# A change to a kernel

A Trainium2 kernel in Tile. Each change is traced through the code before it is run; then its result is given, and at the end why.

## The inputs

From the reference program:

~~~python
D_MODEL = 1024
BATCH = 1
SEQ = 2048
DEPTH = 2
DEC_BATCH = 1
DEC_SEQ = 64
PAST_LEN = 256
CHUNK = 64
HEAD_DIM = 64
N_HEADS_A = 16
N_KV_A = 2
WINDOW_A = 128
PAST_CHUNKS_A = WINDOW_A // CHUNK
N_HEADS_B = 16
PAST_CHUNKS_B = 8
REL_CLIP_B = 128
T5_BUCKETS = 32
T5_MAX_DIST = 128
WIDTH_A = N_HEADS_A * HEAD_DIM
WIDTH_B = N_HEADS_B * HEAD_DIM
IN_A = 2 * WIDTH_A + 2 * N_KV_A * HEAD_DIM
IN_B = 2 * WIDTH_B + 2 * N_HEADS_B * HEAD_DIM
EPS = 1e-6
NEG_INF = -1e30
kernel_name = 'hybrid_streaming_swa_sink_chunkband_step'
_drawn_inputs = setup_inputs
def setup_inputs(seed: int = 0) -> dict:
    key = jax.random.key(seed)
    ks = jax.random.split(key, 20)
    f32 = jnp.float32
    la = min(WINDOW_A, PAST_LEN)
    lb = min(PAST_CHUNKS_B * CHUNK, PAST_LEN)
    nrm = lambda k, shape, s=1.0: (jax.random.normal(k, shape, f32) * s).astype(f32)
    return {
        'x_prompt': nrm(ks[0], (BATCH, SEQ, D_MODEL)),
        'x_sample': nrm(ks[1], (DEC_BATCH, DEC_SEQ, D_MODEL)),
        'cache_k_a': nrm(ks[2], (DEC_BATCH, la, N_KV_A, HEAD_DIM)),
        'cache_v_a': nrm(ks[3], (DEC_BATCH, la, N_KV_A, HEAD_DIM)),
        'cache_k_b': nrm(ks[4], (DEC_BATCH, lb, N_HEADS_B, HEAD_DIM)),
        'cache_v_b': nrm(ks[5], (DEC_BATCH, lb, N_HEADS_B, HEAD_DIM)),
        't5_table': nrm(ks[6], (T5_BUCKETS, N_HEADS_A), 0.3),
        'norm_a': 1.0 + nrm(ks[7], (D_MODEL,), 0.02),
        'w_in_a': nrm(ks[8], (D_MODEL, IN_A), D_MODEL ** -0.5),
        'q_norm_a': 1.0 + nrm(ks[9], (HEAD_DIM,), 0.02),
        'k_norm_a': 1.0 + nrm(ks[10], (HEAD_DIM,), 0.02),
        'sinks_a': nrm(ks[11], (N_HEADS_A,), 0.5),
        'w_out_a': nrm(ks[12], (WIDTH_A, D_MODEL), WIDTH_A ** -0.5),
        'norm_b': 1.0 + nrm(ks[13], (D_MODEL,), 0.02),
        'w_in_b': nrm(ks[14], (D_MODEL, IN_B), D_MODEL ** -0.5),
        'q_norm_b': 1.0 + nrm(ks[15], (HEAD_DIM,), 0.02),
        'k_norm_b': 1.0 + nrm(ks[16], (HEAD_DIM,), 0.02),
        'rel_bias_b': nrm(ks[17], (N_HEADS_B, 2 * REL_CLIP_B + 1), 0.3),
        'w_out_b': nrm(ks[18], (WIDTH_B, D_MODEL), WIDTH_B ** -0.5),
    }
def setup_inputs(seed=0):
    import zlib
    import numpy as np
    out = dict(_drawn_inputs(seed))
    spreads = {}
    factors = {'t5_table': 2.804,
     'norm_a': 2.834,
     'q_norm_a': 8.0,
     'sinks_a': 64.0,
     'norm_b': 2.726,
     'q_norm_b': 8.0,
     'rel_bias_b': 4.377}
    for name, (base, spread) in spreads.items():
        noise = np.random.default_rng([zlib.crc32(name.encode()), seed]).standard_normal(out[name].shape)
        drawn = base * np.exp(spread * noise) if base else spread * noise
        out[name] = __import__('jax').numpy.asarray(drawn.astype(out[name].dtype))
    for name, factor in factors.items():
        out[name] = (out[name] * factor).astype(out[name].dtype)
    return out
~~~

## The kernel

This version passes the check below. Parts that the changes do not touch are left out, as marked.

~~~python
import math
from contextlib import ExitStack
import concourse.bass as bass
import concourse.tile as tile
from concourse import mybir
from concourse.masks import make_identity
from concourse._compat import with_exitstack
F32 = mybir.dt.float32
F32R = mybir.dt.float32r
AF = mybir.ActivationFunctionType
ALU = mybir.AluOpType
AX = mybir.AxisListType
P = 128
D = 1024
KC = 8
SEQ = 2048
TS = 64
TOK = SEQ + TS
UT = 256
NU = SEQ // UT
NT = SEQ // P
NO = 8
OT = TOK // NO
HD = 64
CA = 128
CB = 256
EPS = 1e-6
BIG = 1e30
VL = 383
WB = 3
XB = 3
XR = 5
XN = 7
EARLY = 3
MORE = 4.7
WN = 15
WP = 5
AVG_A = 5.02
AL, AP_ = 0.7, 4
BL, BP_ = 1.8, 4
FR = 0.6
KEEP = [1, 1] + [0] * (NU - 1)
PACE_B = 2.45
PACE_S = 2.9
# ... lines 45 to 50 stand in the diff
    tc: tile.TileContext,
    x0: bass.AP,
    x0_rows: bass.AP,
    w_kv_a: bass.AP,
    w_qg_a: bass.AP,
    w_o_a: bass.AP,
    w_in_b: bass.AP,
    w_o_b: bass.AP,
    norms: bass.AP,
    qk_gain: bass.AP,
    k_gain_row: bass.AP,
    sinks: bass.AP,
    t5_table: bass.AP,
    t5_onehot: bass.AP,
    rel_rev: bass.AP,
    ckt_a: bass.AP,
    cv_a: bass.AP,
    ckt_b: bass.AP,
    cv_b: bass.AP,
# ... lines 70 to 75 stand in the diff
    vb_p: bass.AP,
    ka_s: bass.AP,
    va_s: bass.AP,
    kb_s: bass.AP,
    vb_s: bass.AP,
):
# ... lines 82 to 87 stand in the diff
    def const(shape, name, dt=F32):
# ... lines 89 to 95 stand in the diff
    scores_pool = [None]
    psum_a = psum_b = lambda tag, cols, bufs: psum(tag, cols, bufs, scores_pool[0])
    load = nc.sync.dma_start
    store = nc.sync.dma_start
    ident = const([P, P], "ident")
    make_identity(nc, ident)
    ones = const([P, 2], "ones")
    nc.vector.memset(ones, 1.0)
    mhalf = const([P, 16], "mhalf")
    nc.vector.memset(mhalf, -0.5)
    epst = const([P, 2], "epst")
    nc.vector.memset(epst, EPS)
    gain = const([P, 2, KC], "gain")
    load(gain, norms)
    qkg = const([P, 4], "qkg")
    qsc = const([P, 2], "qsc")
    ksc = const([P, 2], "ksc")
    kgr = const([P, 2, 2 * HD], "kgr")
# ... lines 114 to 116 left out
    held = {}
# ... lines 118 to 136 left out
    def bias_vectors_a():
        oh = held["oh"]
        ps = psum("tp", 512, 1)
        nc.tensor.matmul(ps[:16, :VL], tab[:32, :16], oh[:32, :VL], start=True, stop=True)
        held["va"] = va = t("row", [P, VL], 2)
        nc.vector.tensor_scalar(va[:16, :VL], ps[:16, :VL], -1.0, 1.0, op0=ALU.mult, op1=ALU.mult)
    def bias_vectors_b():
        held["vb"] = vb = t("res", [P, 2 * OT], 2)
        vr = t("res", [P, 2 * OT], 2)
        load(vr[:16, :257], rel_rev)
        nc.vector.memset(vb[:16, 0:127], 0.0)
        nc.vector.tensor_scalar(
            vb[:16, 127:383], vr[:16, 0:256], vr[:16, 0:1], -1.0, op0=ALU.subtract, op1=ALU.mult
        )
    def keep(layer):
        store(vec[layer], held[("va", "vb")[layer]][:16, :VL])
    def spread(layer, q):
        for h in range(4 * q, 4 * q + 4):
            row = t("row", [P, VL], 2)
            ld = load(row, vec[layer, h].partition_broadcast(P))
            st = store(skew[layer, h], row)
# ... lines 158 to 164 stand in the diff
            near = b
        else:
            b = BT[:, 640 * (head % 3) : 640 * (head % 3) + 640]
            near = b[:, 384:640]
            if head < 3:
                nc.gpsimd.memset(b[:, 0:384], 0.0)
        src = skew[layer, head, 0, 127:128]
        load(near, bass.AP(tensor=src.tensor, offset=src.offset, ap=[[VL - 1, P], [1, 256]]))
        nc.gpsimd.memset(near[0:64, 192:256], BIG)
        if layer == 0 or head < 3:
            nc.gpsimd.memset(b[64:128, 0:64], BIG)
        return b
    def spread_first():
        row = t("ph", [P, 6, 256], 2, F32R).bitcast(F32).rearrange("p a b -> p (a b)")[:, : 4 * VL]
        src = vec[0, 0]
        ld = load(
            row.rearrange("p (h v) -> p h v", v=VL),
            bass.AP(tensor=src.tensor, offset=src.offset, ap=[[0, P], [VL, 4], [1, VL]]),
# ... lines 183 to 187 left out
        load(b, bass.AP(tensor=src.tensor, offset=src.offset, ap=[[VL - 1, P], [P * VL, 4], [1, 256]]))
# ... lines 189 to 191 left out
    def copy_caches(i):
        dst, src, n = (
# ... lines 194 to 200 left out
    og = [dr.tile([P, KC, TOK], F32, tag=n, name=n) for n in ("oga", "ogb")]
    x1 = dr.tile([P, KC, TOK], F32, tag="x1", name="x1")
    xs = dr.tile([P, 2 * KC * TOK], F32, tag="xsa", name="xsa")
    xo = dr.tile([P, 4 * NU + 1, 8 * P], F32, tag="xo", name="xo")
    class Item:
        pass
    class Background:
        def __init__(self):
            self.queue, self.anchors, self.cost, self.lazy = [], {}, 0.0, False
        def put(self, cost, fn, urgent=False, lazy=False):
            it = Item()
            it.fn, it.cost, it.urgent = fn, cost, urgent
            if urgent:
                self.queue.insert(sum(q.urgent for q in self.queue), it)
            else:
                self.queue.append(it)
            self.cost += cost
            if not (self.lazy or lazy):
                self.run(it)
            return it
# ... lines 221 to 223 left out
        def run(self, it):
            if it.fn is None:
                return
            fn, it.fn = it.fn, None
            self.queue.remove(it)
            self.cost -= it.cost
            traced = nc.cur_bb.bb.instructions
            start = len(traced)
            fn()
            for x in traced[start:]:
                a = self.anchors.get(x.engine)
                if a is not None and self.lazy:
                    tc.add_manual_dep(
                        x, a.name,
                        mybir.DependencyInfo(mybir.DependencyClass.NoSync, mybir.DependencyReason.DATA),
                        reason="background",
                    )
        def drain(self, budget):
            while self.queue and budget > 0:
                budget -= self.queue[0].cost
                self.run(self.queue[0])
# ... lines 245 to 251 stand in the diff
            for c in range(KC // J):
                chunks.append((src[c // 2, :, J * (c % 2) : J * (c % 2 + 1), :], C, J, J * c))
        spare = 3 if len(specs) > 1 else 0
        def fetch():
            c = len(raws)
            if c < len(chunks):
                src, C, J, _ = chunks[c]
                if spare and c % 2 and c > WB:
                    raw = t("p", [P, 640], 3)[:, :512]
                else:
                    raw = t("wraw", [P, 512], WB)
                rv = raw.rearrange("p (k c) -> p k c", k=J)
                held["w"] = load(rv, src).ins
                raws.append(rv)
        def split(i, w):
# ... lines 267 to 272 stand in the diff
                    nc.scalar.copy(wh, rv)
                    nc.vector.tensor_tensor(wl, rv, wh.bitcast(F32), op=ALU.subtract)
                else:
                    for j in range(J):
                        s = gain[:, g, k0 + j : k0 + j + 1]
                        r = nc.scalar.activation(wh[:, j, :], rv[:, j, :], AF.Identity, scale=s)
                        if C == 256:
                            held["wh"] = r.ins
                        nc.vector.scalar_tensor_tensor(
                            wl[:, j, :], rv[:, j, :], s, wh[:, j, :].bitcast(F32),
                            op0=ALU.mult, op1=ALU.subtract,
                        )
                fetch()
            return fn
        ws, todo = [], []
        for i, (_, C, J, k0) in enumerate(chunks):
            if k0 == 0:
                ws.append([])
            w = Item()
            todo.append((i, w))
            for j in range(J):
                ws[-1].append((w, j))
        def emit(m=len(chunks)):
            while len(raws) < min(WB + spare, len(chunks)):
                fetch()
            for _ in range(min(m, len(todo))):
                i, w = todo.pop(0)
                w.item = bg.put(0.66, split(i, w), lazy=filler.n > 0)
        return ws, fetch, emit
    def weights_of(w, k):
# ... lines 303 to 308 stand in the diff
        v = xx[:, : 4 * T].rearrange("p (e k s) -> p e k s", e=2, k=2)
        return v[:, 0], v[:, 1]
    def load_act(src, o, T, squares=False, joint=False, lead=None, cache=None, cached=False):
        x = Item()
        x.parts, x.items, x.squares, x.sum = [], [], [], []
        raws = []
        def kept(c):
            return cache[:, o * 2 * KC + 4 * c * T : o * 2 * KC + 4 * (c + 1) * T]
        if cached:
            for c in range(4):
                xx = t("xx", [P, 4 * OT], XN, F32R)
                held["last"] = load(xx[:, : 4 * T].bitcast(F32), kept(c)).ins
                x.parts.append(parts_of(xx, T, joint))
            return x
        def fetch():
            c = len(raws)
            if c < 4:
                raw = t("xraw", [P, 2 * OT], XR)
                rv = raw[:, : 2 * T].rearrange("p (k s) -> p k s", k=2)
                held["last"] = load(rv, src[:, 2 * c : 2 * c + 2, o : o + T]).ins
                raws.append(rv)
        def split(c):
            def fn():
                if len(raws) <= c:
                    bg.run(x.squares[c - XB])
                rv = raws[c]
                xx = t("xx", [P, 4 * OT], XN, F32R)
                xh, xl = parts = parts_of(xx, T, joint)
                if joint:
                    nc.scalar.copy(xh[:, :, :T], rv)
                    nc.gpsimd.tensor_tensor(xh[:, :, T:], rv, xh[:, :, :T].bitcast(F32), op=ALU.subtract)
                else:
                    nc.scalar.copy(xh, rv)
                    nc.gpsimd.tensor_tensor(xl, rv, xh.bitcast(F32), op=ALU.subtract)
                x.parts.append(parts)
                if cache is not None:
                    store(kept(c), xx[:, : 4 * T].bitcast(F32))
                if not squares:
                    fetch()
            return fn
        def square(c):
            def fn():
                s2 = t("res", [P, 2 * OT], 2)[:, : 2 * T].rearrange("p (k s) -> p k s", k=2)
                sq = nc.scalar.activation(s2, raws[c], AF.Square)
                if lead is not None and c > 0:
                    behind(sq.ins, held["wh"])
                part = t("ev", [P, 256], 4)[:, : 2 * T if joint else T]
                nc.vector.tensor_tensor(part[:, :T], s2[:, 0], s2[:, 1], op=ALU.add)
                if x.sum:
                    nc.vector.tensor_tensor(x.sum[0][:, :T], x.sum[0][:, :T], part[:, :T], op=ALU.add)
                else:
                    x.sum.append(part)
                if joint and c == 3:
                    nc.vector.tensor_copy(x.sum[0][:, T:], x.sum[0][:, :T])
                fetch()
            return fn
        for _ in range(XB):
# ... lines 366 to 385 left out
    def add_squares(half, m, o, rv):
        s2 = [t("pa", [P, 384], 4)[:, :OT] for _ in range(2)]
        for k in range(2):
            nc.scalar.activation(s2[k], rv[:, k], AF.Square)
        def fn():
            if half or m == 3:
                nc.vector.tensor_tensor(s2[0], s2[0], s2[1], op=ALU.add)
            cut = (o // UT + 1) * UT
            for t0, t1 in ((o, cut), (cut, o + OT)):
                a, b = (s2[k][:, t0 - o : t1 - o] for k in range(2))
                acc = sums_of(t0, t1 - t0)
                if half or m == 3:
                    b = acc
                nc.vector.tensor_tensor(acc, a, b, op=ALU.add)
                if half == 1 and m == 3 and t0 == SEQ:
                    nc.vector.tensor_copy(sums_of(TOK, TS), sums_of(SEQ, TS))
        return fn
    def scales_of(t0, t1):
        ps = psum("o", 512, 1)
# ... lines 405 to 413 left out
    def token_scales(layer, unit, x, ps):
# ... lines 415 to 418 left out
        _, T, tiles = unit
# ... lines 420 to 433 left out
    def row_scales(unit):
        _, T, tiles = unit
        w = len(tiles)
        tt = tiles[0][0]
        acc = t("ms", [P, 4])
        for i, (_, t0, n) in enumerate(tiles):
            r0 = (tt + i) * P
            for h in range(2):
                raw = t("xraw", [P, 2 * OT], XR)
                for d in range(0, P, n):
                    load(raw[d : d + n, 0:512], x0_rows[r0 : r0 + n, 512 * h : 512 * h + 512])
                s2 = t("res", [P, 2 * OT], 2)
# ... lines 446 to 454 left out
    def project_b(e, n, xc, w, res):
        ps = psum("pj", 512, 2)
        for k in range(KC):
            wh, wl = weights_of(w, k)
# ... lines 459 to 466 left out
            else:
                xh, xl = (a[:, k % 4] for a in xc.op["A%d%d" % (e + 1, k // 4 + 1)])
# ... lines 469 to 477 left out
    def operand(xx):
        v = xx[:, : 8 * P].rearrange("p (e k s) -> p e k s", e=2, k=4)
        return v[:, 0], v[:, 1]
    def load_b(unit, hp):
        u, T, tiles = unit
        x = Item()
        x.op, x.items = {}, []
        def cached(n, i):
            xx = t("xx", [P, 4 * OT], XN, F32R)
# ... lines 487 to 492 left out
        if T == TS:
# ... lines 494 to 496 left out
            raw = t("xraw", [P, 2 * OT], XR)[:, :512].rearrange("p (k s) -> p k s", k=8)
            held["last"] = load(raw, x1[:, :, SEQ:TOK]).ins
            def fn():
                xx = t("xx", [P, 4 * OT], XN, F32R)
                x.joint = v = xx[:, : 8 * P].rearrange("p (k s) -> p k s", k=8)
                split(xx, v[:, :, :TS], v[:, :, TS:], raw, 4 * NU)
# ... lines 503 to 505 left out
        raw = {}
# ... lines 507 to 512 left out
        def part(n, src):
            def fn():
                xx = t("xx", [P, 4 * OT], XN, F32R)
                xh, xl = operand(xx)
                split(xx, xh, xl, raw[src], 4 * u + SLOT[n])
                x.op[n] = xh, xl
# ... lines 519 to 526 left out
    def project(tile_, xc, w, C, res, ps=None):
        tt, t0, n = tile_
        ps = ps or psum("pj", 512, 2)
        for k in range(KC):
            wh, wl = weights_of(w, k)
            xh, xl = xc.parts[k // 2]
# ... lines 533 to 539 left out
            else:
                xh, xl = (a[:, k % 2, t0 : t0 + n] for a in (xh, xl))
# ... lines 542 to 549 left out
    def evacuate(layer, tt, n, ps, C, G, b=None):
# ... lines 551 to 561 left out
        for dst, src in pieces:
# ... lines 563 to 569 left out
    def head_norm(n, src, whole=False):
        H = src.shape[1] // HD
        f = []
        def squares_whole():
            sq = t("sq", [P, 256], 2)
# ... lines 575 to 580 left out
        def squares():
            sq = t("sq", [P, 256], 2)
# ... lines 583 to 591 left out
        def scale():
            fv = f[0][:n, :H]
            sv = src.rearrange("p (h d) -> p h d", d=HD)
            nc.vector.tensor_tensor(sv, sv, fv.unsqueeze(2).to_broadcast([n, H, HD]), op=ALU.mult)
        return [bg.put(0.15 * H, squares_whole if whole else squares, True), bg.put(0.1 * H, scale, True)]
    def gate(n, g):
        def fn():
            W = g.shape[1]
            e = t("sq", [P, 256], 2)
            nc.scalar.activation(e[:n, :W], g, AF.Tanh, scale=0.5)
            nc.vector.scalar_tensor_tensor(g, e[:n, :W], 1.0, g, op0=ALU.add, op1=ALU.mult)
        return [bg.put(0.3, fn)]
    def split_v(n, src, vt):
        sv = src.rearrange("p (h d) -> p h d", d=HD)
        nc.scalar.copy(vt[:n, :, 0:HD], sv)
        nc.gpsimd.tensor_tensor(vt[:n, :, HD:P], sv, vt[:n, :, 0:HD].bitcast(F32), op=ALU.subtract)
    def store_kv(layer, n, kn, v, kdst, vdst):
        def fn():
            ko = t("sq", [P, 256], 2)[:, : 2 * HD]
            nc.gpsimd.tensor_tensor(ko[:n], kn, kgr[:n, layer, :], op=ALU.mult)
# ... lines 612 to 622 stand in the diff
            held["VB"] = t("VT", [P, NT, 2 * HD], 1), t("VS", [P, 3, 2 * HD], 1)
        return held["VB"]
    def split_to(dst_hi, dst_lo, src, scale=None):
        if scale is None:
            a = nc.scalar.copy(dst_hi, src)
            b = nc.vector.tensor_tensor(dst_lo, src, dst_hi.bitcast(F32), op=ALU.subtract)
        else:
            a = nc.scalar.activation(dst_hi, src, AF.Identity, scale=scale)
            b = nc.vector.scalar_tensor_tensor(
                dst_lo, src, scale, dst_hi.bitcast(F32), op0=ALU.mult, op1=ALU.subtract
            )
        return a, b
    def load_cache(ktsrc, vsrc, C, both):
        st = t("res", [P, 2 * OT], 2)
        raw, r2, rv = st[:, 0:256], st[:, 128:256], st[:, 256:512]
        load(raw[:, :C], ktsrc)
        if both:
            split_to(KSA[0:64, 0:C], KSA[64:128, 0:C], raw[0:64, :C])
            split_to(KSB[64:128, 0:C], KSB[0:64, 0:C], raw[64:128, :C])
        else:
            load(r2[0:64, :C], ktsrc[64:128, :])
            split_to(KSA[0:64, 0:C], KSA[64:128, 0:C], raw[0:64, :C])
            split_to(KSB[0:64, 0:C], KSB[64:128, 0:C], r2[0:64, :C])
        rvv = rv[:, : C].rearrange("p (c h d) -> p c h d", h=2, d=HD)
        load(rvv, vsrc)
        nt = C // P
        if both:
            nc.scalar.copy(value_tiles()[1][:, :nt], rvv.rearrange("p c h d -> p c (h d)"))
            return
        for c in range(nt):
            split_to(VS[:, c, :, 0:HD], VS[:, c, :, HD:P], rvv[:, c])
    def transpose(out, in_):
# ... lines 655 to 661 stand in the diff
    for q in Q2:
        zero(q[64:128])
    def low_queries():
        turn[0] += 1
        return Q2[turn[0] % 2]
    class Filler:
        def __init__(self):
            self.jobs, self.n, self.gen, self.done, self.total = [], -1, None, 0.0, 0.0
            self.attending = False
        def add(self, prefetch, weights, gen, early=True):
            j = Item()
            j.prefetch, j.weights, j.gen, j.early = prefetch, weights, gen, early
            self.jobs.append(j)
        def step(self):
            if self.gen is None:
# ... lines 677 to 699 left out
            if not self.attending:
                bg.drain(FR * c)
            return True
        def to(self, mark):
            while self.done < mark - 0.01 and self.step():
                pass
    filler = Filler()
    finished = {}
    def layer_a():
        items = []
        st = Item()
        st.w, st.x, st.bias, st.emit = {}, {}, {}, {}
        def add_unit(qd, place, unit):
# ... lines 713 to 719 left out
            def prefetch():
# ... lines 721 to 731 left out
            def weights(*m):
# ... lines 733 to 738 left out
            def take_kv(it, ps):
                tt, t0, n = it.tile
                last = u == NU
# ... lines 742 to 754 left out
            def both(gens):
                left, c = list(gens), [0.0] * len(gens)
# ... lines 757 to 764 left out
            def first():
# ... lines 766 to 783 left out
            def gen():
# ... lines 785 to 823 left out
        def keys(it):
# ... lines 825 to 827 left out
            tp = psum_a("sa", 512, 4)[:, :n]
# ... lines 829 to 841 left out
        def turned(it, done):
            tp = psum("tp", 512, 1)
# ... lines 844 to 870 left out
        def lows(it):
# ... lines 872 to 879 left out
        def scores(it):
# ... lines 881 to 891 left out
            K = (KA, KB)[kv]
            if u == NU:
                K = (KSA, KSB)[kv]
# ... lines 895 to 904 left out
            for h in range(4):
                if h % 2 == 0:
                    S = psum_a("sa", 512, 4)
# ... lines 908 to 952 left out
        def outputs(it):
# ... lines 954 to 956 left out
            O = psum("o", 512, 1)
# ... lines 958 to 995 left out
    def gate_t(GT, n):
        J = GT.shape[1]
        gt = t("gt", [P, 256], 1)
# ... lines 999 to 1001 left out
    def finish_pairs(Ov, gtv, n, dst):
        J = gtv.shape[1]
        o1 = t("o1", [P, 256])
# ... lines 1005 to 1011 left out
    def layer_b():
        its = []
        st = Item()
        st.w, st.x, st.bias, st.emit = {}, {}, {}, {}
        def add_unit(hp, unit):
# ... lines 1017 to 1020 left out
            last = u == NU
            cols = slice(2 * hp * HD, (2 * hp + 2) * HD)
            def prefetch():
# ... lines 1024 to 1027 left out
            def weights(*m):
# ... lines 1029 to 1035 left out
            def take_vg(e, v, g):
                tt, _, n = tiles[e]
# ... lines 1038 to 1041 left out
            def keep_kv(e, v):
                tt, _, n = tiles[e]
# ... lines 1044 to 1049 left out
            def gen():
# ... lines 1051 to 1056 left out
                gt = t("pb", [P, 256], 6).rearrange("p (e d) -> p e d", e=2)
# ... lines 1058 to 1072 left out
        def queries(it):
# ... lines 1074 to 1079 left out
            tp = psum("tp", 512, 1)
# ... lines 1081 to 1095 left out
            def low(hh, rows):
                def fn():
                    nc.vector.scalar_tensor_tensor(
                        q2[rows, hh, :T], qt[hh], qsc[rows, 1:2], q1[rows, hh, :T].bitcast(F32),
                        op0=ALU.mult, op1=ALU.subtract,
                    )
                    nc.vector.scalar_tensor_tensor(
                        kd[hh][halves[1 - hh]], kt[hh], gk[rows], kd[hh][rows].bitcast(F32),
                        op0=ALU.mult, op1=ALU.subtract,
                    )
                    nc.vector.tensor_copy(q1[halves[1 - hh], hh, :T], q1[rows, hh, :T].bitcast(F32))
                return fn
            it.todo = [bg.put(1.0, low(hh, rows), True) for hh, rows in enumerate(halves)]
        def scores(it, i, h):
# ... lines 1110 to 1114 left out
            last = u == NU
# ... lines 1116 to 1130 left out
            S = psum_b("sb", 1024, 2)
            rows = halves[h]
            o = 512 - near
            for c0, c1 in ((0, near), (near, nk)):
                if c0 == c1:
                    continue
                kk = K[:, k0 + c0 : k0 + c1]
                dst = S[:n, o + c0 : o + c1]
# ... lines 1139 to 1167 left out
        def values(it, i, h):
            u, T, tiles = it.unit
            last = u == NU
# ... lines 1171 to 1183 left out
            copy = (nc.scalar.copy, nc.vector.tensor_copy)[i]
# ... lines 1185 to 1193 left out
        def outputs(it):
            u, T, tiles = it.unit
            last = u == NU
            sizes = it.sizes
            O, gt = it.O, it.gt
# ... lines 1199 to 1201 left out
            else:
# ... lines 1203 to 1206 left out
                for kt in range(max(tb - 4, 0), ta + 1):
                    mm.append((vb[:, kt], kt - it.base, 0, UT))
                if ta < 4:
                    mm.append((vb[:, tb], tb - it.base, P, UT))
            for x, (v, c, q0, q1_) in enumerate(mm):
                for h, rows in enumerate(halves):
                    nc.tensor.matmul(
                        O[rows, q0:q1_], v[:, rows], it.pt[h][:, c, q0:q1_],
                        start=x == 0, stop=x == len(mm) - 1,
                        tile_position=(0, rows.start),
                    )
            o1 = t("o1", [P, 256])[:, :T]
            nc.vector.tensor_tensor(o1, O[:, :T], gt[:, 0], op=ALU.mult)
            store(og[1][:, it.hp, u * UT : u * UT + T], o1)
            finished[1, u] = finished.get((1, u), 0) + 1
        def pipeline():
            filler.attending = False
            bg.lazy = True
# ... lines 1225 to 1231 stand in the diff
            prev = pend = None
            for x, it in enumerate(its):
                heads = [(i, h) for h in range(2) for i in range(len(it.unit[2]))]
                c0 = filler.done
                end, near = c0 + (PACE_B if len(heads) == 4 else PACE_S) * len(heads), 1e9
                if x + 2 < len(its):
                    near = its[x + 2].mark
                    if len(its[x + 1].unit[2]) + len(its[x + 2].unit[2]) < 4:
                        near += MORE
                    end = max(its[x + 2].mark, min(end, its[x + 3].mark - 1.0 if x + 3 < len(its) else end))
                def goal(s):
                    filler.to(c0 + min((end - c0) * s / (2 * len(heads)), (near - c0) * s / NS))
                for y, (i, h) in enumerate(heads):
# ... lines 1245 to 1247 left out
                    bg.share(BL, BP_)
                    goal(2 * y + 1)
                    nxt = None
                    if prev is not None:
                        values(*prev)
                        bg.share(BL, BP_)
# ... lines 1254 to 1259 left out
                    goal(2 * y + 2)
                    if y == (QY if len(heads) == 4 else QS) and x + 1 < len(its):
                        queries(its[x + 1])
                        near = 1e9
                assert x + 2 >= len(its) or its[x + 2].ready
            values(*prev)
            filler.to(filler.done + 1.3)
            gates(prev[0])
            filler.to(filler.done + 1.3)
            assert pend is None
# ... lines 1270 to 1289 stand in the diff
                w = st.w
                for m in range(4):
# ... lines 1292 to 1313 stand in the diff
                                held.pop("sq")()
# ... lines 1315 to 1340 stand in the diff
    (512, D),
    (P, 2 * HD),
    (P, 2 * HD),
    (CB, D),
    (CB, D),
]
def _t5_onehot():
    import numpy as np
    rel = np.arange(VL) - 255
    n = np.abs(rel)
# ... lines 1351 to 1353 left out
    oh = np.zeros((32, VL), np.float32)
    oh[b, np.arange(VL)] = 1.0
    return oh
def kernel(**inputs):
# ... lines 1358 to 1413 left out
    ins["ck_a_rows"] = np.stack(
        [a["cache_k_a"][0].reshape(CA, 2 * HD), a["cache_v_a"][0].reshape(CA, 2 * HD)]
    )
    ins["ck_b_rows"] = np.stack(
        [a["cache_k_b"][0].reshape(CB, D), a["cache_v_b"][0].reshape(CB, D)]
    )
    nc = _bacc.Bacc("TRN2", target_bir_lowering=False, num_devices=1, dynamic_dma_scratch_size=1024)
    arrays, args = {}, []
    for name, arr in ins.items():
        arr = np.ascontiguousarray(arr)
        arrays[f"in_{name}_dram"] = arr
        args.append(
            nc.dram_tensor(f"in_{name}_dram", arr.shape, _mybir.dt.from_np(arr.dtype), kind="ExternalInput").ap()
        )
    for i, shape in enumerate(_OUTS):
        args.append(nc.dram_tensor(f"out_{i}_dram", shape, _mybir.dt.float32, kind="ExternalOutput").ap())
    with _tile.TileContext(nc, schedule_with_timeline_sim=True) as tc:
# ... lines 1431 to 1437 stand in the diff
~~~

## The check

Each version is built for the chip and then run in the instruction-level simulator with its race detector on. The run must end, and the outputs must be finite and agree with the reference within bounds. A version can fail by a data race, a semaphore race, a deadlock, NaN or inf, wrong values, a read of memory that it has not written, or a refusal by the build. The simulator fills memory that was never written with NaN and refuses most reads of bytes that still belong to an earlier tile. Tile gives a tile its slot at its first write; tiles of one tag take their slots in the order in which the code first writes them, while other ready work may be reordered; a deadlock over slots is found when the kernel is built. The race detector takes semaphore waits and drains, with what follows from them, as order. Queue order serves between TensorE's matmuls and transposes, except in the row-tile case below; on another engine it does not order a compute instruction's write after an earlier compute instruction's read, whatever the distance. It also counts as data races, when nothing orders them, two engines on one PSUM bank and 32-partition quadrant, reads included; two matmuls from different row tiles of one tiling mode into one bank and quadrant; and two Pool instructions in which different Q7 cores both read or both write the same 16 partitions, the cores being counted from each operand's start partition. A wait on an engine's compute instruction covers its earlier compute instructions. Most reads of SBUF or PSUM bytes last written under another tensor's name are refused, padding included.

## Change 1, to the kernel above

~~~diff
--- before.py
+++ after.py
@@ -45,6 +45,11 @@
 QY = 1
 QS = 0
 NS = 4
+DT = 256
+ATTENTION = {
+    "p", "ph", "pl", "q1", "G", "gt", "o1", "pa", "pb", "sq", "f", "nm", "sm", "VT", "VS",
+}
+AHEAD = 2
 @with_exitstack
 def hybrid_encoder_kernel(
     ctx: ExitStack,
@@ -70,6 +75,7 @@
     ck_a_rows: bass.AP,
     ck_b_rows: bass.AP,
     y: bass.AP,
+    y_s: bass.AP,
     ka_p: bass.AP,
     va_p: bass.AP,
     kb_p: bass.AP,
@@ -82,6 +88,8 @@
     nc = tc.nc
     cp = ctx.enter_context(tc.tile_pool(name="cp", bufs=1))
     sb = ctx.enter_context(tc.tile_pool(name="sb", bufs=2))
+    attention = ExitStack()
+    at = attention.enter_context(tc.tile_pool(name="at", bufs=1, reuse_waits="tile"))
     pp = ctx.enter_context(tc.tile_pool(name="pp", bufs=2, space=bass.MemoryType.PSUM))
     dr = ctx.enter_context(tc.tile_pool(name="dr", bufs=1, space=bass.MemoryType.DRAM))
     uid = [0]
@@ -89,7 +97,10 @@
         return cp.tile(shape, dt, tag=name, name=name)
     def t(tag, shape, bufs=2, dt=F32):
         uid[0] += 1
-        return sb.tile(shape, dt, tag=tag, name=f"{tag}_{uid[0]}", bufs=bufs)
+        pool = at if tag in ATTENTION else sb
+        return pool.tile(shape, dt, tag=tag, name=f"{tag}_{uid[0]}", bufs=bufs)
+    def lasting(shape, name, dt=F32):
+        return at.tile(shape, dt, tag=name, name=name, bufs=1)
     def psum(tag, cols, bufs, pool=None):
         uid[0] += 1
         return (pool or pp).tile([P, cols], F32, tag=tag, name=f"{tag}_{uid[0]}", bufs=bufs)
@@ -158,7 +169,7 @@
             if layer or q:
                 behind(ld.ins, held["last"])
                 behind(st.ins, held["last"])
-    BT = const([P, 3 * 640], "BT")
+    BT = lasting([P, 3 * 640], "BT")
     def bias_tile(layer, head):
         if layer == 0:
             b = BT[:, 256 * (head % 7) : 256 * (head % 7) + 256]
@@ -245,7 +256,7 @@
         def share(self, least, parts):
             self.drain(max(least, self.cost / parts))
     bg = Background()
-    def load_weights(g, *specs):
+    def load_weights(g, *specs, small=-1):
         chunks, raws = [], []
         for src, C in specs:
             J = 512 // C
@@ -267,6 +278,12 @@
             def fn():
                 _, C, J, k0 = chunks[i]
                 rv = raws[i]
+                if i == small:
+                    w.h, w.l = ([t("ev", [P, 256], 4, F32R) for _ in range(2)] for _ in range(2))
+                    for e in range(2):
+                        split_to(w.h[e], w.l[e], rv[:, 0, 256 * e : 256 * e + 256])
+                    fetch()
+                    return
                 w.h = wh = t("wh", [P, J, C], WN, F32R)
                 w.l = wl = t("wl", [P, J, C], WN, F32R)
                 if g is None:
@@ -303,6 +320,12 @@
         wt, j = w[k]
         bg.run(wt.item)
         return wt.h[:, j, :], wt.l[:, j, :]
+    def weight_columns(w, k, c0, n):
+        wt, j = w[k]
+        bg.run(wt.item)
+        if isinstance(wt.h, list):
+            return tuple(a[c0 // 256][:, c0 % 256 : c0 % 256 + n] for a in (wt.h, wt.l))
+        return tuple(a[:, j, c0 : c0 + n] for a in (wt.h, wt.l))
     def parts_of(xx, T, joint):
         if joint:
             return xx[:, : 4 * T].rearrange("p (k s) -> p k s", k=2), None
@@ -612,11 +635,11 @@
             store(kdst, ko[:n])
             store(vdst, v)
         return bg.put(0.1, fn)
-    KA = const([P, SEQ], "KA", F32R)
-    KB = const([P, SEQ], "KB", F32R)
+    KA = lasting([P, SEQ], "KA", F32R)
+    KB = lasting([P, SEQ], "KB", F32R)
     VT = t("VT", [P, NT, 2, P], 1, F32R)
-    KSA = const([P, CB + TS], "KSA", F32R)
-    KSB = const([P, CB + TS], "KSB", F32R)
+    KSA = lasting([P, CB + TS], "KSA", F32R)
+    KSB = lasting([P, CB + TS], "KSB", F32R)
     VS = t("VS", [P, 3, 2, P], 1, F32R)
     def value_tiles():
         if "VB" not in held:
@@ -655,7 +678,7 @@
         n = in_.shape[0]
         nc.tensor.transpose(out, in_, ident[:n, :n])
     halves = [slice(0, 64), slice(64, 128)]
-    Q2 = [const([P, 512], f"q2_{i}", F32R) for i in range(2)]
+    Q2 = [lasting([P, 512], f"q2_{i}", F32R) for i in range(2)]
     turn = [0]
     def zero(x):
         nc.gpsimd.memset(x.bitcast(F32), 0.0)
@@ -1225,7 +1248,7 @@
             zero(value_tiles()[1][TS:, 2])
             for q in Q2:
                 zero(q[0:64, 256:512])
-            filler.to(its[1].mark - 3.0)
+            filler.to(its[1].mark - 5.12)
             queries(its[0])
             filler.to(its[1].mark)
             filler.attending = True
@@ -1270,20 +1293,20 @@
             filler.to(filler.done + 2.6)
             outputs(prev[0])
         return pipeline
-    def output_jobs(layer, half, xin, xout):
+    def output_jobs(layer, half, xin, xout, W, count, early=True, small=-1):
         st = Item()
         st.x, st.emit = {}, None
         def weights(*m):
             if st.emit is None:
-                (st.w,), _, st.emit = load_weights(None, ((w_o_a, w_o_b)[layer][half], 512))
+                (st.w,), _, st.emit = load_weights(None, ((w_o_a, w_o_b)[layer][half], 512), small=small)
             st.emit(*m)
         def add_unit(j):
-            o = j * OT
+            o = j * W
             def prefetch():
                 for u, T, tiles in units:
-                    if u * UT < o + OT and u * UT + T > o:
+                    if u * UT < o + W and u * UT + T > o:
                         assert finished[layer, u] == (4 * len(tiles), 8)[layer]
-                st.x[j] = x = load_act(og[layer], o, OT)
+                st.x[j] = x = load_act(og[layer], o, W)
                 return x
             def gen():
                 oc = st.x.pop(j)
@@ -1292,22 +1315,22 @@
                     if m % 2 == 0:
                         c = 4 * half + m
                         res = t("res", [P, 2 * OT], 2)
-                        rv = res.rearrange("p (k s) -> p k s", k=2)
-                        load(rv, xin[:, c : c + 2, o : o + OT])
+                        rv = res[:, : 2 * W].rearrange("p (k s) -> p k s", k=2)
+                        load(rv, xin[:, c : c + 2, o : o + W])
                     ps = psum("pj", 512, 2)
                     for k in range(KC):
                         oh, ol = (a[:, k % 2, :] for a in oc.parts[k // 2])
-                        wh, wl = (a[:, m * P : (m + 1) * P] for a in weights_of(w, k))
-                        nc.tensor.matmul(ps[:, :OT], wh, oh, start=k == 0, stop=False)
-                        nc.tensor.matmul(ps[:, :OT], wh, ol, start=False, stop=False)
-                        nc.tensor.matmul(ps[:, :OT], wl, oh, start=False, stop=k == KC - 1)
+                        wh, wl = weight_columns(w, k, m * P, P)
+                        nc.tensor.matmul(ps[:, :W], wh, oh, start=k == 0, stop=False)
+                        nc.tensor.matmul(ps[:, :W], wh, ol, start=False, stop=False)
+                        nc.tensor.matmul(ps[:, :W], wl, oh, start=False, stop=k == KC - 1)
                         if k < KC - 1:
-                            yield 3 * OT / 2400
-                    nc.vector.tensor_tensor(rv[:, m % 2], ps[:, :OT], rv[:, m % 2], op=ALU.add)
+                            yield 3 * W / 2400
+                    nc.vector.tensor_tensor(rv[:, m % 2], ps[:, :W], rv[:, m % 2], op=ALU.add)
                     if "sq" in held:
                         held.pop("sq")()
                     if m % 2:
-                        store(xout[:, c : c + 2, o : o + OT], rv)
+                        store(xout[:, c : c + 2, o : o + W], rv)
                         if layer == 0:
                             held["sq"] = add_squares(half, m, o, rv)
                             if half == 1 and j == NO - 1 and m == 3:
@@ -1315,26 +1338,234 @@
                     if m == 3:
                         key = ("x1", "y")[layer], j
                         finished[key] = finished.get(key, 0) + 1
-                    yield 3 * OT / 2400
-            filler.total += 96 * OT / 2400
-            filler.add(prefetch, weights if j == 0 else None, gen)
-        for j in range(NO):
+                    yield 3 * W / 2400
+            filler.total += 96 * W / 2400
+            filler.add(prefetch, weights if j == 0 else None, gen, early)
+        for j in range(count):
             add_unit(j)
+        return st
+    def sample_output(st):
+        raw, res = (t("xraw", [P, 2 * OT], XR)[:, :512].rearrange("p (k s) -> p k s", k=KC) for _ in range(2))
+        load(raw, og[1][:, :, SEQ:TOK])
+        load(res, x1[:, :, SEQ:TOK])
+        xx = t("xx", [P, 4 * OT], XN, F32R)
+        x = xx[:, : 8 * P].rearrange("p (k s) -> p k s", k=KC)
+        nc.scalar.copy(x[:, :, :TS], raw)
+        nc.gpsimd.tensor_tensor(x[:, :, TS:], raw, x[:, :, :TS].bitcast(F32), op=ALU.subtract)
+        def work(half):
+            ps = psum("pj", 512, 2)
+            rt = psum("tp", 512, 1)
+            for k in range(KC):
+                wide = 256 if isinstance(st[half].w[k][0].h, list) else 512
+                for c in range(0, 512, wide):
+                    wh, wl = weight_columns(st[half].w, k, c, wide)
+                    out = ps[:, c : c + wide]
+                    if k == 0:
+                        nc.tensor.matmul(out, x[:, k], wh, start=True, stop=False)
+                    nc.tensor.matmul(out[:TS], x[:, k, :TS], wl, start=False, stop=False)
+                    if k > 0:
+                        nc.tensor.matmul(out, x[:, k], wh, start=False, stop=k == KC - 1)
+            for m in range(4):
+                transpose(rt[:TS, m * P : (m + 1) * P], res[:, 4 * half + m])
+            a = t("xraw", [P, 2 * OT], XR)[:, :512]
+            nc.scalar.copy(a, ps)
+            nc.vector.tensor_tensor(a[:TS], ps[:TS], a[TS:], op=ALU.add)
+            nc.vector.tensor_tensor(a[:TS], rt[:TS], a[:TS], op=ALU.add)
+            store(y_s[:, 512 * half : 512 * half + 512], a[:TS])
+        return work
+    def block_output(ow, pw, st):
+        LAST = (SEQ - 2 * DT) // (2 * DT)
+        s = Item()
+        s.A, s.R, s.x, s.T, s.turn = {}, {}, {}, {}, 0
+        def ot(tag, shape, bufs, dt=F32):
+            uid[0] += 1
+            return ow.tile(shape, dt, tag=tag, name=f"{tag}_{uid[0]}", bufs=bufs)
+        def banks():
+            s.turn += 1
+            if s.turn % 4 == 3:
+                return [psum("pj", 512, 2) for _ in range(2)]
+            if s.turn % 4 == 0:
+                return [psum("tp", 512, 1), psum("o", 512, 1)]
+            w = psum("pw", 1024, 2, pw)
+            return [w[:, :512], w[:, 512:]]
+        def weight_raw(k):
+            q = {}
+            for pair in (((1, 1), (0, 1)), ((0, 0), (1, 0))):
+                r = ot("R", [P, 1024], 6)
+                for e, (i, n) in enumerate(pair):
+                    q[i, n] = v = r[:, 512 * e : 512 * e + 512]
+                    kk = 4 * i + k
+                    load(v, w_o_b[n, kk // 2, :, kk % 2, :])
+            s.q = q
+        def weight_sums(k):
+            q = s.q
+            t3, t2, t1, t4 = q[0, 1], q[0, 0], q[1, 1], q[1, 0]
+            op = nc.vector.tensor_tensor
+            op(t3, q[1, 1], t3, op=ALU.subtract)
+            op(t2, t2, t3, op=ALU.add)
+            op(t4, t4, t2, op=ALU.subtract)
+            op(t1, t1, t2, op=ALU.subtract)
+            for n, v in (("t2", t2), ("t3", t3), ("t1", t1)):
+                w = ot("tw", [P, 2, 512], 12, F32R)
+                split_to(w[:, 0], w[:, 1], v)
+                s.T[n, k] = w[:, 0], w[:, 1]
+            s.last = t4
+        def weight_last(k, v):
+            def fn():
+                w = t("wh", [P, 1, 512], WN, F32R)[:, 0], t("wl", [P, 1, 512], WN, F32R)[:, 0]
+                split_to(w[0], w[1], v)
+                s.T["t4", k] = w
+            return fn
+        def columns(n, k, m):
+            if n[0] == "t":
+                return tuple(a[:, m * P : m * P + P] for a in s.T[n, k])
+            i, j = int(n[1]), int(n[2])
+            return weight_columns(st[j].w, 4 * i + k, m * P, P)
+        def pair(x):
+            return x.rearrange("p (k s) -> p k s", k=2)
+        def raw(b, i, j):
+            if b >= LAST:
+                return
+            o = 2 * DT * (b + 1) + i * DT
+            out = []
+            for c in range(2):
+                if (i, j) == (0, 1) or (i, j, c) == (1, 1, 1):
+                    r = ot("oq", [P, 512], 3)
+                else:
+                    r = t("xraw", [P, 2 * OT], XR)[:, :512]
+                k = 4 * j + 2 * c
+                load(pair(r), og[1][:, k : k + 2, o : o + DT])
+                out.append(r)
+            s.A[b, i, j] = out
+        def residual(b, i, j):
+            if b >= LAST:
+                return
+            o = 2 * DT * (b + 1) + i * DT
+            s.R[b, i, j] = r = ot("R", [P, 1024], 6)
+            load(r.rearrange("p (k s) -> p k s", k=4), x1[:, 4 * j : 4 * j + 4, o : o + DT])
+        def operand(g):
+            b, n = divmod(g, 7)
+            if b >= LAST:
+                return
+            A = lambda i, j: s.A[b, i, j]
+            op = nc.vector.tensor_tensor
+            if n == 1:
+                s.A[b, "s1"] = [ot("os", [P, 512], 4) for _ in range(2)]
+                s.A[b, "s2"] = [ot("os", [P, 512], 4) for _ in range(2)]
+            out = []
+            for c in range(2):
+                if n == 1:
+                    op(s.A[b, "s1"][c], A(1, 0)[c], A(1, 1)[c], op=ALU.add)
+                    op(s.A[b, "s2"][c], s.A[b, "s1"][c], A(0, 0)[c], op=ALU.subtract)
+                elif n == 3:
+                    op(A(1, 0)[c], A(0, 0)[c], A(1, 0)[c], op=ALU.subtract)
+                elif n == 6:
+                    s2 = s.A[b, "s2"][c]
+                    op(s2, A(0, 1)[c], s2, op=ALU.subtract)
+                key = ((b, 0, 0), (b, "s2"), (b, 0, 1), (b, 1, 0), (b, "s1"), (b, 1, 1), (b, "s2"))[n]
+                a = s.A[key][c]
+                xx = t("xx", [P, 4 * OT], XN, F32R)
+                hi, lo = xx[:, :512], xx[:, 512:1024]
+                nc.scalar.copy(hi, a)
+                e = nc.vector if c else nc.gpsimd
+                e.tensor_tensor(lo, a, hi.bitcast(F32), op=ALU.subtract)
+                out.append((pair(hi), pair(lo)))
+            s.x[g] = out
+        def product(b, n):
+            g = 7 * b + n
+            if n == 2:
+                raw(b + 1, 0, 0)
+            elif n == 3:
+                residual(b + 1, 0, 0)
+                residual(b + 1, 0, 1)
+            elif n == 4:
+                raw(b + 1, 1, 0)
+                raw(b + 1, 1, 1)
+            elif n == 5:
+                raw(b + 1, 0, 1)
+                residual(b + 1, 1, 1)
+                residual(b + 1, 1, 0)
+            operand(g + AHEAD)
+            x = s.x.pop(g)
+            name = "ababcbc"[n]
+            first = n in (0, 1, 4)
+            if first:
+                s.bank[name] = banks()
+            acc = s.bank[name]
+            w = ("w00", "t2", "w10", "t3", "t1", "t4", "w11")[n]
+            R = lambda i, j: s.R[b, i, j]
+            def add(e, i, j, srcs):
+                r = R(i, j)
+                e.tensor_tensor(r[:, 512 * h : 512 * h + 512], srcs, r[:, 512 * h : 512 * h + 512], op=ALU.add)
+            if n == 0:
+                p1 = ot("p1", [P, 1024], 2)
+            for h in range(2):
+                for e in range(2):
+                    m = 2 * h + e
+                    dst = acc[h][:, DT * e : DT * e + DT]
+                    for k in range(4):
+                        xh, xl = (a[:, k % 2] for a in x[k // 2])
+                        wh, wl = columns(w, k, m)
+                        nc.tensor.matmul(dst, wh, xh, start=first and e == 0 and k == 0, stop=False, skip_group_check=True)
+                        nc.tensor.matmul(dst, wh, xl, start=False, stop=False, skip_group_check=True)
+                        nc.tensor.matmul(dst, wl, xh, start=False, stop=k == 3, skip_group_check=True)
+                if n == 0:
+                    c = p1[:, 512 * h : 512 * h + 512]
+                    nc.scalar.copy(c, acc[h])
+                    for i, j in ((0, 1), (1, 1), (1, 0)):
+                        add(nc.gpsimd, i, j, c)
+                else:
+                    i, j = ((0, 1), (0, 0), (1, 1), (1, 1), (1, 0), (0, 1))[n - 1]
+                    add(nc.vector, i, j, acc[h])
+            if n in (2, 4, 5, 6):
+                o = 2 * DT * (b + 1) + i * DT
+                store(y[:, 4 * j : 4 * j + 4, o : o + DT], R(i, j).rearrange("p (k s) -> p k s", k=4))
+        s.bank = {}
+        def run(sample):
+            left = filler.total - filler.done
+            lows = []
+            for k in range(4):
+                weight_raw(k)
+                weight_sums(k)
+                bg.put(0.7, weight_last(k, s.last), lazy=True)
+                filler.to(filler.done + left / 5)
+            raw(0, 0, 0)
+            raw(0, 1, 0)
+            raw(0, 1, 1)
+            work = sample()
+            operand(0)
+            raw(0, 0, 1)
+            for i, j in ((0, 1), (1, 1), (1, 0), (0, 0)):
+                residual(0, i, j)
+            filler.to(filler.total)
+            work(1)
+            operand(1)
+            work(0)
+            bg.drain(1e9)
+            for b in range(LAST):
+                for n in range(7):
+                    product(b, n)
+        return run
     with tc.manual_schedule(engines={mybir.EngineType.PE}):
         attend_a = layer_a()
         for half in range(2):
-            output_jobs(0, half, x0, x1)
+            output_jobs(0, half, x0, x1, OT, NO)
         attend_b = layer_b()
-        for half in range(2):
-            output_jobs(1, half, x1, y)
+        st = {1: output_jobs(1, 1, x1, y, DT, 2)}
+        st[0] = output_jobs(1, 0, x1, y, DT, 2, False, 7)
         with tc.tile_pool(name="pa", bufs=4, space=bass.MemoryType.PSUM) as scores_pool[0]:
             attend_a()
         with tc.tile_pool(name="pb", bufs=2, space=bass.MemoryType.PSUM) as scores_pool[0]:
             attend_b()
         filler.attending = False
-        filler.to(filler.total)
+        attention.close()
+        with tc.tile_pool(name="ow", bufs=1, reuse_waits="tile") as ow, tc.tile_pool(
+            name="pw", bufs=2, space=bass.MemoryType.PSUM, reuse_waits="tile"
+        ) as pw:
+            block_output(ow, pw, st)(lambda: sample_output(st))
 _OUTS = [
-    (P, KC, TOK),
+    (P, KC, SEQ),
+    (TS, D),
     (P, 2 * HD),
     (P, 2 * HD),
     (512, D),
@@ -1431,7 +1662,7 @@
         hybrid_encoder_kernel(tc, *args)
     r = _run(nc, [arrays], core_ids=[0])
     got = [r.results[0][f"out_{i}_dram"] for i in range(len(_OUTS))]
-    yt = got[0].transpose(2, 1, 0).reshape(1, TOK, D)
-    return (yt[:, :SEQ], yt[:, SEQ:]) + tuple(
-        got[i].reshape(1, got[i].shape[0], got[i].shape[1] // HD, HD) for i in range(1, len(_OUTS))
+    yt = got[0].transpose(2, 1, 0).reshape(1, SEQ, D)
+    return (yt, got[1].reshape(1, TS, D)) + tuple(
+        got[i].reshape(1, got[i].shape[0], got[i].shape[1] // HD, HD) for i in range(2, len(_OUTS))
     )
~~~

### Trace

1. The diff, hunk by hunk.
- `DT = 256`, `AHEAD = 2`, the `ATTENTION` tag set; new output `y_s`.
- New SBUF pool `at`; `t()` routes attention tags to it; `BT`, `KA`, `KB`, `KSA`, `KSB`, `Q2` move there through `lasting`.
- `load_weights(small=)`: one chunk is split into four `ev` tiles; `weight_columns` slices either form.
- The pacing constant 3.0 becomes 5.12.
- `output_jobs` takes width `W` and `count`; layer 1 covers tokens 0..511 only.
- `sample_output`: tags `xraw`, `xx`, PSUM `pj`, `tp`; stores `y_s`.
- `block_output`: seven-product scheme over tokens 512..2047; tags `R`, `tw`, `oq`, `os`, `p1` in pool `ow`, and `xraw`, `xx`, `wh`, `wl`, PSUM `pw`, `pj`, `tp`, `o`.
- Driver, `_OUTS` and host reshape.

2. PSUM space. `tp` 1 + `o` 1 + `pj` 2 = 4 banks; `pw` is 2 × 1024 fp32 = 4 banks, opened after `pb` closes. The total is 8. `LAST = 1536 // 512 = 3`. Turns 1..9 give pw, pw, pj, tp/o, pw, pw, pj, tp/o, pw. Group a lives over n = 0, 2, group b over 1, 3, 5, group c over 4, 6. Turn 5 (product (1,1)) reuses turn 1's slot, last read at (0,2). Turn 9 at (2,4) follows turn 5, ended at (1,5). The banks fit.

3. SBUF space. `ow` holds R 24 + tw 48 + oq 6 + os 8 + p1 8 = 94 KiB, after `attention.close()`. The sizes of `pl`, `q1`, `G` and others in `at` stand in omitted lines, so no total can be formed.

4. Is the algebra right? `t3 = q11 - q01`, `t2 = q00 + t3`, `t4 = q10 - t2`, `t1 = q11 - t2 = q01 - q00`. Operands: A00, s2 = A10 + A11 − A00, A01, A00 − A10, s1 = A10 + A11, A11, A01 − s2. Call the products M0..M6.
- R00 gets M0 + M2 = A00·B00 + A01·B10.
- R11 gets M0, then M1 + M3, then M4: the A00 terms cancel, leaving A10·B01 + A11·B11.
- R10 gets M0 and M1 + M3 + M5 = A10·B00 + A11·B10.
- R01 gets M0, M1, and M4 + M6 = A00·B01 + A01·B11.
Stores happen at n = 2, 4, 5, 6, each after the last add to that block. The four blocks are exact.

5. Do two groups in one bank spoil each other? `start=first and e == 0 and k == 0`. The Trainium skill, "PSUM — Partial Sum Buffer", states that the first flagged matmul clears the bits of the whole bank, and that later groups on disjoint columns overwrite where bits are clear. Columns 256..511 (e = 1) are therefore overwritten at first use and accumulated later. In `work`, `small=7` makes only k = 7 narrow; k = 0 is 512 wide, so `start=True` is issued once.

6. Operand legality in `work`. `tensor_tensor(a[:TS], ps[:TS], a[TS:])` and the `rt` add each take one PSUM input. The VectorE read of `ps` depends on `a`, written by `nc.scalar.copy(a, ps)`, which orders the two readers of the bank. GpSimd adds read `p1`, an SBUF copy, never `acc`.

7. Steady-state slots. `xraw` (XR = 5) per block: A00 ×2, A10 ×2, A11[0]; `oq` (3): A01 ×2, A11[1]. `raw(b+1,0,0)` at n = 2 follows `operand` 3, traced at n = 1, the last reader of A00 and A10. `raw(b+1,1,1)` at n = 4 follows operand 5, traced at n = 3. `raw(b+1,0,1)` at n = 5 follows operand 6. `R` at n = 5: R10, R01, two from n = 3, two new = 6 = bufs. From product (0,2) onward each refill has a traced release before it.

8. The prologue in `run`, counted for `xraw`:
- `raw(0, 0, 0)`: two tiles, count 2.
- `raw(0, 1, 0)`: two tiles, count 4.
- `raw(0, 1, 1)`: c = 0 takes `xraw`, c = 1 takes `oq`; count 5.
- `work = sample()`: `load(raw, og[1][:, :, SEQ:TOK])` is the sixth first write, `load(res, ...)` the seventh.
With five slots, the sixth write needs one of the five block tiles released; earlier `load_act` tiles only free slots for those five. Can any be released?

9. Last readers of the five.
- A00[c] is read in `operand(0)` by `nc.scalar.copy(hi, a)`, the first write of a new `xx` tile, and again in operands 1 and 3.
- A10[c] is read last in operand 3 by `nc.scalar.copy(hi, a)` and the `lo` subtraction, into another new `xx`.
- A11[0] is read last in operand 5, likewise into a new `xx`.
All of these `xx` tiles are traced after the one in `sample_output`, whose first write is `nc.scalar.copy(x[:, :, :TS], raw)`. Tiles of one tag are first written in code order, so none of them can be written before that copy. The copy reads `raw`, and `raw` waits for an `xraw` slot. The chain is: load of `raw` → release of a block tile → an operand's `xx` write → the sample's `xx` write → load of `raw`. It is a closed cycle, built from printed lines and independent of timing.

10. The same shortage continues. `a = t("xraw", ...)` in `work(1)` and `work(0)` adds two more, and TensorE is under `manual_schedule`, with both `work` calls before `product(0, 0)`. No product can run early to free `xx` slots and ease the count.

11. `wh`/`wl` (WN = 15): `st[1]` holds 8, `st[0]` holds 7, `weight_last` adds 4. Chunks 0..3 of `st[1]` are never read by `columns` (only w00, w10, w11), so they free after `work(1)`, giving four slots. That works if `st[0]` is written before the `t4` tiles; the deciding filler lines are left out. Since `work(1)` needs the sample's `x`, these four tiles hang behind step 9 as well.

12. Remaining places. `output_jobs` at `W = 256` uses `res[:, :512]` of a 528-wide tile and `xx[:, :1024]` of 1056. `y` is written for 0..511 by the jobs and 512..2047 by the blocks; `y_s` both halves. Whether a background item asks for an `at` tag after the close depends on omitted lines.

13. Weighing. Arithmetic, the PSUM flags of `block_output`, banks and steady-state rotation close. The slot cycle of steps 8 and 9 holds on every schedule, and such a cycle is found when the kernel is built, before any simulated access. An SBUF refusal could come earlier but cannot be shown from the printed sizes. The forecast is a deadlock over `xraw` and `xx` slots at the sample load.

Verdict before the run: it deadlocks (chance of passing: 6 in 100).

### Result

The version deadlocked.

~~~text
DeadlockException: Deadlock detected!
Tile xraw_5316_25841 (needed by I-25843, InstDMACopy from kernel.py::1349) is waiting for a slot of tag 'xraw' of pool 'sb' (bufs=5); all of that tag's slots are held by xraw_5310_25829, xraw_5311_25831, xraw_5312_25833, xraw_5313_25835, xraw_5314_25837.
Tile wh_5283_25666 (needed by I-25668, InstTensorCopy from kernel.py::650) is waiting for a slot of tag 'wh' of pool 'sb' (bufs=15); all of that tag's slots are held by wh_5033_24405, wh_5039_24429, wh_5042_24435, wh_5045_24441, wh_5050_24461, wh_5116_24745, wh_5120_24763, wh_5122_24767, wh_5210_25257, wh_5218_25303, wh_5221_25309, wh_5224_25315, wh_5231_25344, wh_5234_25350, wh_5236_25354.
Tile oq_5357_26200 (needed by I-26201, InstDMACopy from kernel.py::1437) is waiting for a slot of tag 'oq' of pool 'ow' (bufs=3); all of that tag's slots are held by oq_5315_25839, oq_5321_25854, oq_5322_25856.
Tile R_5325_25862 (needed by I-25863, InstDMACopy from kernel.py::1445) is waiting for a slot of tag 'R' of pool 'ow' (bufs=6); all of that tag's slots are held by R_5277_25644, R_5286_25691, R_5294_25737, R_5303_25786, R_5323_25858, R_5324_25860.
If the tiles on a line above must be live at the same time, raise bufs= for their tag or give some of them another tag.
  line 1661, in kernel: with _tile.TileContext(nc, schedule_with_timeline_sim=True) as tc:
~~~

## Why change 1 failed

Another version passed the same check. Against the failing version:

~~~diff
--- before.py
+++ after.py
@@ -1355,19 +1355,19 @@
         def work(half):
             ps = psum("pj", 512, 2)
             rt = psum("tp", 512, 1)
-            for k in range(KC):
+            for k in (0, 7, 1, 2, 3, 4, 5, 6):
                 wide = 256 if isinstance(st[half].w[k][0].h, list) else 512
                 for c in range(0, 512, wide):
                     wh, wl = weight_columns(st[half].w, k, c, wide)
                     out = ps[:, c : c + wide]
                     if k == 0:
                         nc.tensor.matmul(out, x[:, k], wh, start=True, stop=False)
-                    nc.tensor.matmul(out[:TS], x[:, k, :TS], wl, start=False, stop=False)
+                    nc.tensor.matmul(out[:TS], x[:, k, :TS], wl, start=False, stop=False, skip_group_check=wide < 512)
                     if k > 0:
-                        nc.tensor.matmul(out, x[:, k], wh, start=False, stop=k == KC - 1)
+                        nc.tensor.matmul(out, x[:, k], wh, start=False, stop=k == 6, skip_group_check=wide < 512)
             for m in range(4):
                 transpose(rt[:TS, m * P : (m + 1) * P], res[:, 4 * half + m])
-            a = t("xraw", [P, 2 * OT], XR)[:, :512]
+            a = t("res", [P, 2 * OT], 2)[:, :512]
             nc.scalar.copy(a, ps)
             nc.vector.tensor_tensor(a[:TS], ps[:TS], a[TS:], op=ALU.add)
             nc.vector.tensor_tensor(a[:TS], rt[:TS], a[:TS], op=ALU.add)
@@ -1403,13 +1403,16 @@
             op = nc.vector.tensor_tensor
             op(t3, q[1, 1], t3, op=ALU.subtract)
             op(t2, t2, t3, op=ALU.add)
-            op(t4, t4, t2, op=ALU.subtract)
+            if k % 2 == 0:
+                s.t4 = ot("p1", [P, 1024], 2)
+            keep4 = s.t4[:, 512 * (k % 2) : 512 * (k % 2) + 512]
+            op(keep4, t4, t2, op=ALU.subtract)
             op(t1, t1, t2, op=ALU.subtract)
             for n, v in (("t2", t2), ("t3", t3), ("t1", t1)):
                 w = ot("tw", [P, 2, 512], 12, F32R)
                 split_to(w[:, 0], w[:, 1], v)
                 s.T[n, k] = w[:, 0], w[:, 1]
-            s.last = t4
+            s.last = keep4
         def weight_last(k, v):
             def fn():
                 w = t("wh", [P, 1, 512], WN, F32R)[:, 0], t("wl", [P, 1, 512], WN, F32R)[:, 0]
@@ -1523,7 +1526,7 @@
         s.bank = {}
         def run(sample):
             left = filler.total - filler.done
-            lows = []
+            work = sample()
             for k in range(4):
                 weight_raw(k)
                 weight_sums(k)
@@ -1532,15 +1535,14 @@
             raw(0, 0, 0)
             raw(0, 1, 0)
             raw(0, 1, 1)
-            work = sample()
             operand(0)
             raw(0, 0, 1)
             for i, j in ((0, 1), (1, 1), (1, 0), (0, 0)):
                 residual(0, i, j)
             filler.to(filler.total)
             work(1)
+            work(0)
             operand(1)
-            work(0)
             bg.drain(1e9)
             for b in range(LAST):
                 for n in range(7):
~~~

The first message line is the cause. In `run`, `raw(0, 0, 0)`, `raw(0, 1, 0)` and `raw(0, 1, 1)` take 2 + 2 + 1 = 5 `xraw` tiles (`XR = 5`), matching the five holders xraw_5310 to xraw_5314 and oq_5315_25839. `work = sample()` then asks a sixth, xraw_5316_25841, for `load(raw, og[1][:, :, SEQ:TOK])`. None of the five is released before an operand has copied it into an `xx` tile (A00 in operand 0, A10 in operand 3, A11[0] in operand 5), and those `xx` tiles are ordered behind the sample's `xx`, whose first write reads `raw`. Tile's rules decide it: a slot is taken at the first write, in code order within a tag, and freed after the last reader.

The `wh` line follows: 8 + 7 = 15 slots, likely freed first by `work(1)`. The `R` line hangs on the `wh` line: each `t4` pins an `R` tile until `weight_last` gets a `wh` slot, so 4 + 2 residuals fill six.

The repair cures these. Hoisting `work = sample()` puts the sample's `raw` and `xx` ahead of the block's, so `raw` is released without waiting for an operand, and `a` moves to tag `res`. The sample's `res` and four block tiles then fill the five `xraw` slots; A11[0] gets its slot once `work(0)` has read `res`, and `operand(1)`, its first reader, is now traced after `work(0)`. `keep4` in `p1` unpins `R`.

On a chip. The build stops while the instructions are being ordered, so no program exists and nothing reaches a chip.

The trace in hindsight. The forecast was right. Steps 8 and 9 decided it: five block tiles, the sample load as sixth, and the cycle through `xx`. Step 10's shortage is real; the passing version moves `a` to `res`.

Step 11 rested on left-out filler lines; the message shows the `wh` request waiting behind 15 holders, as step 11 expected. Step 7 counted `R` only in steady state, so the prologue pinning of four `R` tiles by `t4` was missed. Steps 3 and 12 rested on omitted lines; the passing version keeps the same `ow` tags, bufs and `attention.close()`, which settles both for the simulator, and its pass supports step 4 and the part of step 5 on `block_output`. It does not test step 5's part on `work` as written: the passing version also changes the order of `k`, the `stop` and `skip_group_check` there, and the trace did not ask whether the group check accepts the narrow k = 7 matmuls.

To carry over. When a new prologue loads several tiles of one tag ahead of their readers, count the live tiles per tag in code order against `bufs`. For the first request over the limit, check whether any holder's last reader can run without the waiting tile, including through first-write order on another tag.
